# A change to a kernel

A Trainium2 kernel in Tile. Each change is traced through the code before it is run; then its result is given, and at the end why.

## The inputs

From the reference program:

~~~python
D_MODEL = 1024
BATCH = 1
SEQ = 1024
DEPTH = 1
MLA_HEADS = 4
QK_NOPE_DIM = 128
QK_ROPE_DIM = 64
QK_DIM = QK_NOPE_DIM + QK_ROPE_DIM
V_HEAD_DIM = 128
Q_LORA_RANK = 512
KV_LORA_RANK = 256
MLA_WIDTH = MLA_HEADS * V_HEAD_DIM
ROPE_THETA = 10000.0
Q_BLOCK = 128
POOL_WINDOWS = (2, 4, 8, 16)
POOL_GROUPS = len(POOL_WINDOWS)
POOL_WIDTH = D_MODEL - MLA_WIDTH
POOL_GROUP_DIM = POOL_WIDTH // POOL_GROUPS
MIX_WIDTH = MLA_WIDTH + POOL_WIDTH
IN_SPLITS = (Q_LORA_RANK, KV_LORA_RANK, QK_ROPE_DIM, MLA_WIDTH, POOL_WIDTH, POOL_WIDTH)
IN_WIDTH = sum(IN_SPLITS)
RMS_EPS = 1e-6
LN_EPS = 1e-5
kernel_name = "hybrid_mla_multiscale_pool_deepnorm"
_drawn_inputs = setup_inputs
def setup_inputs(seed: int = 0) -> dict:
    key = jax.random.key(seed)
    ks = jax.random.split(key, 12)
    beta = (8.0 * DEPTH) ** -0.25
    nrm = jax.random.normal
    return {
        "x": nrm(ks[0], (BATCH, SEQ, D_MODEL), jnp.float32),
        "positions": jnp.broadcast_to(jnp.arange(SEQ, dtype=jnp.int32), (BATCH, SEQ)),
        "w_in": nrm(ks[1], (D_MODEL, IN_WIDTH), jnp.float32) * D_MODEL ** -0.5,
        "q_norm_g": 1.0 + 0.05 * nrm(ks[2], (Q_LORA_RANK,), jnp.float32),
        "w_uq": nrm(ks[3], (Q_LORA_RANK, MLA_HEADS * QK_DIM), jnp.float32) * Q_LORA_RANK ** -0.5,
        "kv_norm_g": 1.0 + 0.05 * nrm(ks[4], (KV_LORA_RANK,), jnp.float32),
        "w_ukv": nrm(ks[5], (KV_LORA_RANK, MLA_HEADS * (QK_NOPE_DIM + V_HEAD_DIM)), jnp.float32) * KV_LORA_RANK ** -0.5,
        "pool_w": nrm(ks[6], (POOL_GROUPS, POOL_GROUP_DIM, POOL_GROUP_DIM), jnp.float32) * POOL_GROUP_DIM ** -0.5,
        "pool_scale": 1.0 + 0.1 * nrm(ks[7], (POOL_WIDTH,), jnp.float32),
        "w_out": nrm(ks[8], (MIX_WIDTH, D_MODEL), jnp.float32) * (MIX_WIDTH ** -0.5) * beta,
        "ln_g": 1.0 + 0.05 * nrm(ks[9], (DEPTH, D_MODEL), jnp.float32),
        "ln_b": 0.02 * nrm(ks[10], (DEPTH, D_MODEL), jnp.float32),
    }
def setup_inputs(seed=0):
    import zlib
    import numpy as np
    out = dict(_drawn_inputs(seed))
    spreads = {}
    factors = {'q_norm_g': 8.0, 'kv_norm_g': 8.0, 'pool_scale': 3.105, 'ln_b': 2.924}
    for name, (base, spread) in spreads.items():
        noise = np.random.default_rng([zlib.crc32(name.encode()), seed]).standard_normal(out[name].shape)
        drawn = base * np.exp(spread * noise) if base else spread * noise
        out[name] = __import__('jax').numpy.asarray(drawn.astype(out[name].dtype))
    for name, factor in factors.items():
        out[name] = (out[name] * factor).astype(out[name].dtype)
    return out
~~~

## The kernel

This version passes the check below. Parts that the changes do not touch are left out, as marked.

~~~python
import heapq
from contextlib import ExitStack
from fractions import Fraction
import concourse.bass as bass
import concourse.tile as tile
from concourse import mybir
BF16 = mybir.dt.bfloat16
F32 = mybir.dt.float32
F32R = mybir.dt.float32r
I32 = mybir.dt.int32
AF = mybir.ActivationFunctionType
ALU = mybir.AluOpType
AX = mybir.AxisListType
P = 128
S = 1024
KD = 8
NH = 4
NB = S // P
SCALE = 192.0 ** -0.5
ALPHA = 2.0 ** 0.25
RMS_EPS = 1e-6
LN_EPS = 1e-5
NEG = -(2.0 ** 120)
PI = 3.14159265358979
WINDOWS = (2, 4, 8, 16)
N_BIG = 41
N_F32 = 13
LOADED = 18700.0
SCRATCH = 1024
UNIT_ORDER = (2, 3, 4, 0, 6, 5, 1, 7)
SIDE_AT = (9, 12, 16, 28, 20, 22, 29)
TAIL = (0, 320, 512, 768, 1024)
LAG = 3
PS_KINDS = {
# ... lines 35 to 38 left out
C_ID, C_ONE, C_INV, C_CNT, C_HALF, C_END = 0, 128, 256, 257, 272, 280
C_MASK, C_ALL = 280, 408
def two_pi_parts():
    digits = "3.14159265358979323846264338327950288419716939937510582097494459230781640628620899"
    pi = Fraction(digits.replace(".", "")) / 10 ** (len(digits) - 2)
    rest, parts = 1 / (2 * pi), []
    for _ in range(5):
        e = 0
        while rest * Fraction(2) ** e < 2 ** 11:
            e += 1
        part = Fraction(int(rest * Fraction(2) ** e)) / Fraction(2) ** e
        parts.append(float(part))
        rest -= part
    return parts
INV_2PI = two_pi_parts()
class Op:
    pass
class Issue:
    def __init__(self, plan, eng, real):
        self.plan, self.eng, self.real = plan, eng, real
    def __getattr__(self, method):
        def note(*args, **kw):
            self.plan.note(self.eng, method, getattr(self.real, method), args, kw)
        return note
class Planner:
    ENGINES = ("tensor", "vector", "scalar", "gpsimd", "sync")
    LAT = {
# ... lines 66 to 68 left out
    def __init__(self, nc, tc, plan):
        self.tc, self.plan = tc, plan
        self.ops, self.access, self.pool_of, self.pools, self.avail = [], {}, {}, {}, {}
        self.preset, self.tracked, self.static = {}, set(), None
        for e in self.ENGINES:
            setattr(self, e, Issue(self, e, getattr(nc, e)))
    def tile(self, pool, kind, count, shape, dt):
        names = self.pools.setdefault(kind, (count, []))[1]
        k = len(names)
        if self.plan is None:
            tag = f"plan{shape[1]}" if kind in PS_KINDS else kind
            t = pool.tile(shape, dt, tag=tag, bufs=1, name=f"{kind}_{k}")
        elif kind in PS_KINDS:
            b = PS_KINDS[kind][1][self.plan["slot"][kind, k]]
            t = pool.tile([P, 2, 512] if b < 2 else [P, 512], dt, tag=f"place{b}", bufs=1, name=f"{kind}_{k}")
            if b < 2 and len(shape) == 2:
                t = t[:, 0, :]
        elif kind == "f":
            t = self.static[self.plan["slot"][kind, k]]
        else:
            t = pool.tile(shape, dt, tag=f"{kind}_{self.plan['slot'][kind, k]}", bufs=1, name=f"{kind}_{k}")
        names.append(t.tensor.name)
        self.pool_of[t.tensor.name] = kind
        return t
    @staticmethod
    def cols(ap):
        n = 1
        for _, c in ap.ap[1:]:
            n *= c
        return n
    @staticmethod
    def region(ap):
        row = 1
        for d in ap.tensor.shape[1:]:
            row *= d
        if bass.MemoryType.PSUM in str(ap.space):
            return ap.tensor.name, 0, P, 0, row
        p0, c0 = divmod(ap.offset, row)
        return ap.tensor.name, p0, p0 + ap.ap[0][1], c0, c0 + 1 + sum((n - 1) * st for st, n in ap.ap[1:])
# ... lines 108 to 170 left out
    def schedule(self, t0):
# ... lines 172 to 189 left out
        bank = [t0] * 6
        queue = {k: sorted((t for t in names if t in first), key=first.get) for k, (_, names) in self.pools.items()}
        slot = {t: q for t, (_, q) in self.preset.items()}
        free = dict.fromkeys(self.ENGINES, t0)
        waiting = {e: [o for o in ops if o.eng == e and not o.open] for e in self.ENGINES}
        dma_free, table = LOADED, None
        def fresh(o):
            return sorted((t for t in o.tiles if t in self.pool_of and t not in slot), key=first.get)
        def place(k):
            c = [(bank[b], q) for q, b in enumerate(PS_KINDS[k][1]) if bank[b] is not None]
            return min(c) if c else None
# ... lines 201 to 221 left out
        for _ in ops:
# ... lines 223 to 255 left out
            for q in follow[o.i]:
# ... lines 257 to 262 left out
                if not q.open:
                    waiting[q.eng].append(q)
        return {
            "end": max(o.end for o in ops),
# ... lines 267 to 269 left out
    def issue(self):
        last = {}
        for _, o in sorted(zip(self.plan["start"], self.ops), key=lambda x: (x[0], x[1].i)):
            fn, args, kw = o.call
            ins = fn(*args, **kw).ins
            if o.eng in last:
                self.tc.add_manual_dep(
                    ins, last[o.eng],
                    mybir.DependencyInfo(mybir.DependencyClass.NoSync, mybir.DependencyReason.DATA),
                    reason="planned order",
                )
            last[o.eng] = ins.name
class Acc:
    def __init__(self, tiles):
        self.tiles = tiles
        if len(tiles) == 1:
            self.parts = [(tiles[0].rearrange("p a b -> p (a b)"), slice(0, 1024))]
        else:
            self.parts = [(tiles[0], slice(0, 512)), (tiles[1], slice(512, 1024))]
        self.banks = [(self.bank(n), slice(n * 512, n * 512 + 512)) for n in range(2)]
    def bank(self, n):
        return self.tiles[0][:, n, :] if len(self.tiles) == 1 else self.tiles[n]
class Layer:
    def __init__(self, ctx, tc, d, out, plans):
        self.tc, self.nc, self.d, self.out, self.plans = tc, tc.nc, d, out, plans
        c = ctx.enter_context(tc.tile_pool(name="const", bufs=1))
        man = ctx.enter_context(tc.tile_pool(name="man", bufs=1))
        self.cst = c.tile([P, C_END], F32, name="cst")
        self.prm = c.tile([P, 10], F32, name="prm")
        self.pp = c.tile([93, 2, 11], I32, name="pp")
        self.cmp = c.tile([93, 11], F32, name="cmp")
        self.viol = c.tile([93, 1], F32, name="viol")
        self.flag = c.tile([1, 1], I32, name="flag")
        self.warm = c.tile([P, 256], BF16, name="warm")
        self.one = c.tile([93, 1], F32, name="one")
        self.maskf = c.tile([P, 128], F32, name="maskf")
        self.small = c.tile([P, 96], F32, name="small")
        self.stats = c.tile([P, 36], F32, name="stats")
        self.ones_r = c.tile([P, 128], F32R, name="ones_r")
        self.r_parts = c.tile([P, 8], F32R, name="r_parts")
        self.lohi = c.tile([P, 2, 8], F32, name="lohi")
        self.m = [man.tile([P, S], F32, name=f"m{i}") for i in range(N_F32)]
        dram = ctx.enter_context(tc.tile_pool(name="spill", bufs=1, space=bass.MemoryType.DRAM))
        self.silu_d = [dram.tile([P, S], F32, name=f"silu_d{i}") for i in range(4)]
        self.yb_d = [dram.tile([P, S], F32, name=f"yb_d{i}") for i in range(4)]
        cst = self.cst
        self.ident = cst[:, C_ID : C_ID + 128]
        self.ones = cst[:, C_ONE : C_ONE + 128]
        self.inv = cst[:, C_INV : C_INV + 1]
        self.cnt = cst[:, C_CNT : C_CNT + 15]
        self.half = cst[:, C_HALF : C_HALF + 8]
    def start(self):
        nc, d, m = self.nc, self.d, self.m
        nc.sync.dma_start(self.pp, d["pos_pair"].rearrange("a p t -> p a t"))
        for k in range(KD):
            nc.sync.dma_start(m[8 + k // 2][:, (k % 2) * 512 : (k % 2) * 512 + 512], d["w_ga"][k])
            for c in [slice(0, 512), slice(512, 1024)] if k == 0 else [slice(0, 1024)]:
                nc.sync.dma_start(m[k][:, c], d["xt"][k][:, c])
        nc.sync.dma_start(self.cst, d["consts"][:, :C_END])
        nc.sync.dma_start(self.prm, d["params"])
        nc.sync.dma_start(self.maskf, d["consts"][:, C_END:C_ALL])
        nc.vector.memset(self.warm, 0.0)
        nc.vector.memset(self.one, 1.0)
        nc.vector.tensor_tensor(out=self.cmp, in0=self.pp[:, 0, :], in1=self.pp[:, 1, :], op=ALU.is_ge)
        nc.vector.tensor_reduce(out=self.viol, in_=self.cmp, axis=AX.X, op=ALU.add)
        with self.tc.tile_pool(name="psf", bufs=1, space=bass.MemoryType.PSUM) as pf:
            wu = pf.tile([P, 256], F32, name="warmup")
            for _ in range(8):
                nc.tensor.matmul(wu, self.warm[:, 0:128], self.warm, start=True, stop=True)
            ps = pf.tile([1, 1], F32, name="psflag")
            nc.tensor.matmul(ps, self.viol, self.one, start=True, stop=True)
            nc.vector.tensor_copy(self.flag, ps)
        return nc.values_load(self.flag[0:1, 0:1], min_val=0, max_val=1023)
    def sub(self, o, a, b):
        self.E.vector.tensor_tensor(out=o, in0=a, in1=b, op=ALU.subtract)
    def mul(self, o, a, b):
        self.E.vector.tensor_tensor(out=o, in0=a, in1=b, op=ALU.mult)
    def add(self, o, a, b):
        self.E.vector.tensor_tensor(out=o, in0=a, in1=b, op=ALU.add)
    def low(self, lo, src, hi, pool=False):
        eng = self.E.gpsimd if pool else self.E.vector
        eng.tensor_tensor(out=lo, in0=src, in1=hi.bitcast(F32), op=ALU.subtract)
    def split(self, h, l, src, pool=False):
        self.E.scalar.copy(h, src)
        self.low(l, src, h, pool)
    def split_acc(self, h, l, acc):
        for f, c in acc.parts:
            self.E.scalar.copy(h[:, c], f)
            self.low(l[:, c], f, h[:, c])
    def T(self, dt=F32R):
        return self.E.tile(self.big, "b", N_BIG, [P, S], dt)
    def F(self):
        return self.E.tile(None if self.plans else self.big, "f", N_F32, [P, S], F32)
    def acc(self):
        if self.stage == 1:
            return Acc([self.E.tile(self.ps, "x2", 1, [P, 2, 512], F32)])
        self.n_acc += 1
        if self.n_acc % 2:
            return Acc([self.E.tile(self.ps, "ap"[self.stage // 2] + "2", 2, [P, 2, 512], F32)])
        return Acc([self.bank(), self.bank()])
    def bank(self):
        kind = ("a1", "x1", "p1")[self.stage]
        return self.E.tile(self.ps, kind, len(PS_KINDS[kind][1]), [P, 512], F32)
    def mm(self, acc, w, x, nk, wk):
        for k in range(nk):
            for s, (a, b) in enumerate(((w[0], x[0][k]), (w[0], x[1][k]), (w[1], x[0][k]))):
                for n in range(2):
                    self.E.tensor.matmul(
                        acc.bank(n), a[:, wk(k)], b[:, n * 512 : n * 512 + 512],
                        start=(k == 0 and s == 0), stop=(k == nk - 1 and s == 2),
                    )
    def run(self, ctx, full):
        tc = self.tc
        tag = "full" if full else "fast"
        self.E = Planner(self.nc, tc, self.plans and self.plans[full])
        self.big = ctx.enter_context(tc.tile_pool(name=f"big_{tag}", bufs=1))
        self.ps = ctx.enter_context(tc.tile_pool(name=f"ps_{tag}", bufs=1, space=bass.MemoryType.PSUM))
        self.n_acc = self.stage = 0
        self.full = full
        E, m = self.E, self.m
        if self.plans:
            E.static = m
        E.tracked = {t.tensor.name for t in self.silu_d + self.yb_d}
        for i in range(12):
            E.preset[m[i].tensor.name] = ("f", i)
            E.pool_of[m[i].tensor.name] = "f"
        for k in range(KD):
            E.avail[m[k].tensor.name] = [(0, 512, 5100.0 + 1960.0 * k), (512, 1024, 5700.0 + 1960.0 * k)]
            if k:
                E.avail[m[k].tensor.name] = [(0, 1024, 7000.0 + 1960.0 * k)]
            E.avail.setdefault(m[8 + k // 2].tensor.name, []).append(
                ((k % 2) * 512, (k % 2) * 512 + 512, 4250.0 if k == 0 else 5750.0 + 1960.0 * k)
            )
        for t in (self.cst, self.prm):
            E.avail[t.tensor.name] = [(0, 1 << 20, 23500.0)]
        self.in_projection()
        self.up_projections()
        self.attention()
        self.out_projection()
        if self.plans is None:
            self.plan = self.E.schedule(4100.0)
        else:
            self.E.issue()
    PAIRS = (("u0", "g0"), ("u1", "g1"), ("u2", "g2"), ("u3", "g3"), ("q0", "q1"), ("q2", "q3"), ("kv0", "kv1"))
    W_IN = [n for p in PAIRS for n in p]
    def load(self, src):
        t = self.F()[:, : src.shape[1]]
        self.E.sync.dma_start(t, src)
        return t
    def load_split(self, src):
        raw, t = self.load(src), (self.T(), self.T())
        self.split(*t, raw)
        return t
    def load_pair(self, i):
        if i < len(self.PAIRS):
            self.raw[i] = [self.load(self.d["w_in"][self.W_IN.index(n)]) for n in self.PAIRS[i]]
    def prepare(self, i):
        if i >= len(self.PAIRS):
            return
        ra, rb = self.raw.pop(i)
        lo, hi = slice(0, 512), slice(512, 1024)
        h1, l1 = self.T(), self.T()
        self.split(h1, l1, ra)
        s12, s34 = self.F(), self.F()
        self.add(s12[:, lo], rb[:, lo], rb[:, hi])
        self.sub(s12[:, hi], s12[:, lo], ra[:, lo])
        self.sub(s34[:, lo], ra[:, lo], rb[:, lo])
        self.sub(s34[:, hi], ra[:, hi], s12[:, hi])
        h2, l2 = self.T(), self.T()
        self.split(h2, l2, s12)
        t = self.T()
        self.split(t[:, lo], t[:, hi], rb[:, hi])
        h3, l3 = self.T(), self.T()
        self.split(h3, l3, s34)
        self.left[i] = {
            "a11": (h1[:, lo], l1[:, lo]), "a12": (h1[:, hi], l1[:, hi]), "a22": (t[:, lo], t[:, hi]),
            "s1": (h2[:, lo], l2[:, lo]), "s2": (h2[:, hi], l2[:, hi]),
            "s3": (h3[:, lo], l3[:, lo]), "s4": (h3[:, hi], l3[:, hi]),
        }
    def multiply(self, i):
        E, left, right = self.E, self.left.pop(i), self.right
        def product(bank, a, b, first=True):
            for k in range(4):
                for s, (p, q) in enumerate(((0, 0), (0, 1), (1, 0))):
                    E.tensor.matmul(
                        bank, left[a][p][:, k * 128 : k * 128 + 128], right[b][k][q],
                        start=(first and k == 0 and s == 0), stop=(k == 3 and s == 2), skip_group_check=not first,
                    )
        c1, c2, t1, t2 = (self.F() for _ in range(4))
        lo, hi = slice(0, 512), slice(512, 1024)
        x, v = self.bank(), self.bank()
        product(x, "a11", "b11")
        E.scalar.copy(t1[:, lo], x)
        product(v, "a12", "b21")
        self.add(c1[:, lo], v, t1[:, lo])
        product(x, "s2", "t2", False)
        E.scalar.copy(t1[:, hi], x)
        y = self.bank()
        product(y, "s1", "t1")
        E.scalar.copy(t2[:, lo], y)
        product(x, "s3", "t3", False)
        E.scalar.copy(t2[:, hi], x)
        self.add(c2[:, hi], t2[:, hi], t2[:, lo])
        v = self.bank()
        product(v, "a22", "t4")
        self.sub(c2[:, lo], t2[:, hi], v)
        product(y, "s4", "b22", False)
        self.add(c1[:, hi], y, t1[:, hi])
        return c1, c2
    def right_sums(self):
        lo, hi = slice(0, 512), slice(512, 1024)
        m, right = self.m, self.right
        def put(name, j, raw):
            h, l = self.T(), self.T()
            self.split(h, l, raw)
            right.setdefault(name, []).extend((h[:, c], l[:, c]) for c in (lo, hi))
        for j in range(2):
            r1, r2, r3 = self.F(), self.F(), self.F()
            for i, c in enumerate((lo, hi)):
                a, b = m[2 * j + i], m[4 + 2 * j + i]
                self.sub(r1[:, c], a[:, hi], a[:, lo])
                self.sub(r2[:, c], b[:, hi], r1[:, c])
                self.sub(r3[:, c], b[:, hi], a[:, hi])
            put("t2", j, r2)
            put("t1", j, r1)
            put("t3", j, r3)
            for i, c in enumerate((lo, hi)):
                self.sub(r2[:, c], r2[:, c], m[4 + 2 * j + i][:, lo])
            put("t4", j, r2)
    def gate_a(self):
        E, m = self.E, self.m
        E.scalar.copy(self.cmp[:1, 0:1], self.one[:1, :])
        ga = [self.acc() for _ in range(4)]
        for _ in range(5):
            E.tensor.matmul(ga[3].bank(1)[:, 0:256], self.warm[:, 0:128], self.warm, start=True, stop=True)
        self.xs = []
        for k in range(KD):
            if k < 4 and k % 2 == 0:
                halves = [(self.T(), self.T()) for _ in range(2)]
            elif k >= 4:
                t = (self.T(), self.T())
            if k < 4:
                c = slice((k % 2) * 512, (k % 2) * 512 + 512)
                self.xs.append([(h[:, c], l[:, c]) for h, l in halves])
            else:
                self.xs.append([tuple(x[:, n * 512 : n * 512 + 512] for x in t) for n in range(2)])
            if k % 2 == 0:
                gh, gl = self.T(), self.T()
            c = slice((k % 2) * 512, (k % 2) * 512 + 512)
            raw = m[8 + k // 2][:, c]
            (E.scalar.copy if k else E.vector.tensor_copy)(gh[:, c], raw)
            if k < 4:
                for n, (h, l) in enumerate(self.xs[k]):
                    src = m[k][:, n * 512 : n * 512 + 512]
                    (E.vector.tensor_copy if k == 0 else E.scalar.copy)(h, src)
                for n, (h, l) in enumerate(self.xs[k]):
                    self.low(l, m[k][:, n * 512 : n * 512 + 512], h)
            else:
                self.split(*t, m[k])
            self.low(gl[:, c], raw, gh[:, c])
            def mm(j, s, banks=(0, 1)):
                w, x = ((gh, 0), (gh, 1), (gl, 0))[s]
                c0 = c.start + j * 128
                for n in banks:
                    E.tensor.matmul(
                        ga[j].bank(n), w[:, c0 : c0 + 128], self.xs[k][n][x],
                        start=(k == 0 and s == 0), stop=(k == KD - 1 and s == 2),
                    )
            if k == 0:
                for n in range(2):
                    for j in range(4):
                        mm(j, 0, (n,))
                for s in (1, 2):
                    for j in range(4):
                        mm(j, s)
            elif k < KD - 1:
                for s in range(3):
                    for j in range(4):
                        mm(j, s)
            else:
                for j in range(4):
                    for s in range(3):
                        mm(j, s)
        xs = self.xs
        self.right = {
            "b11": [xs[k][0] for k in range(4)], "b21": [xs[k][0] for k in range(4, 8)],
            "b22": [xs[k][1] for k in range(4, 8)],
        }
        E.vector.tensor_copy(self.ones_r, self.ones)
        kr = self.load(self.d["w_kr"])
        self.w_kr = self.T()
        tv = self.w_kr.rearrange("p (k c) -> p k c", k=8)
        r = kr.rearrange("p (k c) -> p k c", k=8)
        E.scalar.copy(tv[:, :, 0:64], r)
        self.low(tv[:, :, 64:128], r, tv[:, :, 0:64])
        self.right_sums()
        self.load_pair(0)
        self.prepare(0)
        self.load_pair(1)
        for j in range(4):
            t = self.F()
            for f, c in ga[j].parts:
                E.scalar.activation(t[:, c], f, AF.Silu)
            E.sync.dma_start(self.silu_d[j], t)
    def k_rope_raw(self):
        acc, kt = self.acc(), self.F()
        for k in range(KD):
            for s in range(2):
                for b in range(2):
                    self.E.tensor.matmul(
                        acc.bank(b), self.w_kr[:, k * 128 : k * 128 + 128], self.xs[k][b][s],
                        start=(k == 0 and s == 0), stop=(k == KD - 1 and s == 1),
                    )
        for f, c in acc.parts:
            self.E.scalar.copy(kt[0:64, c], f[64:128, :])
            self.add(kt[0:64, c], f[0:64, :], kt[0:64, c])
        self.kt = kt
    def tables(self):
        E = self.E
        pi = self.F()
        posi, ints = pi[:, 0:256].bitcast(I32), pi[:, 256:512].bitcast(I32)
        for c in range(4):
            E.sync.dma_start(
                posi[32 * c : 32 * c + 32, :], self.d["pos"][:, 256 * c : 256 * c + 256].partition_broadcast(32)
            )
        w = self.F()
        ang, fr, turns, turn = (w[:, 256 * i : 256 * i + 256] for i in range(4))
        hl = self.T()
        ah, al = hl[:, 0:256], hl[:, 256:512]
        E.vector.tensor_copy(fr, posi)
        E.vector.tensor_scalar(out=ang, in0=fr, scalar1=self.inv, scalar2=None, op0=ALU.mult)
        E.vector.tensor_copy(ah, ang)
        self.low(al, ang, ah)
        first = True
        for c in INV_2PI:
            for a in (ah.bitcast(F32), al.bitcast(F32)):
                E.vector.tensor_scalar(out=ints, in0=a, scalar1=c, scalar2=None, op0=ALU.mult)
                E.vector.scalar_tensor_tensor(
                    out=turns if first else fr, in0=a, scalar=c, in1=ints, op0=ALU.mult, op1=ALU.subtract
                )
                if not first:
                    self.add(turns, turns, fr)
                first = False
        sc = self.sc = pi[:, 512:1024]
        for off, o in ((0.0, 0), (0.25, 256)):
            E.vector.tensor_scalar(out=turn, in0=turns, scalar1=off, scalar2=None, op0=ALU.add)
            E.vector.tensor_copy(ints, turn)
            self.sub(fr, turn, ints)
            E.vector.tensor_scalar(out=fr, in0=fr, scalar1=-0.4999999, scalar2=0.4999999, op0=ALU.max, op1=ALU.min)
            E.scalar.activation(sc[:, o : o + 256], fr, AF.Sin, scale=2.0 * PI)
    def spread(self):
        E, sc = self.E, self.sc
        self.cos4, self.sin4 = self.F(), self.F()
        for c in range(4):
            for r in range(4):
                for t, o in ((self.sin4, 0), (self.cos4, 256)):
                    E.sync.dma_start(
                        t[32 * r : 32 * r + 32, 256 * c : 256 * c + 256], sc[32 * c : 32 * c + 32, o : o + 256]
                    )
    def rstd(self, squares, inv_n, dst, mult=None):
        E, tmp = self.E, self.small[:, 80:88]
        h, l, own = self.T(), self.T(), self.F()
        self.split(h, l, squares)
        acc = self.acc()
# ... lines 634 to 644 left out
        E.vector.tensor_reduce(out=tmp, in_=own.rearrange("p (b c) -> p b c", c=128), axis=AX.X, op=ALU.add)
        E.vector.tensor_scalar(out=tmp, in0=tmp, scalar1=inv_n, scalar2=RMS_EPS, op0=ALU.mult, op1=ALU.add)
        E.gpsimd.tensor_tensor(out=dst, in0=tmp, in1=self.half, op=ALU.pow)
# ... lines 648 to 663 left out
        E, acc = self.E, self.acc()
# ... lines 665 to 680 left out
    def k_rope(self):
        kt, ka, kb = self.kt, self.F(), self.F()
# ... lines 683 to 691 left out
        for t in self.kk:
            self.E.sync.dma_start(t[64:128, :].bitcast(F32), t[0:64, :].bitcast(F32))
    def pool_window(self, g):
        E, small = self.E, self.small
        w, u = WINDOWS[g], self.u[g]
        cur, step = u, 1
        bufs = [self.F() for _ in range(1 if w == 2 else 2)]
        i = 0
        while step < w:
            o = bufs[i % 2]
            i += 1
            self.add(o[:, step:], cur[:, step:], cur[:, : S - step])
            E.gpsimd.tensor_copy(o[:, :step], cur[:, :step])
            cur, step = o, step * 2
        pl = self.F()
        E.vector.scalar_tensor_tensor(out=pl, in0=cur, scalar=1.0 / w, in1=u, op0=ALU.mult, op1=ALU.subtract)
        head = small[:, 16 : 16 + w - 1]
        self.mul(head, cur[:, : w - 1], self.cnt[:, : w - 1])
        self.sub(pl[:, : w - 1], head, u[:, : w - 1])
        self.pooled[g] = (self.T(), self.T())
        self.split(*self.pooled[g], pl)
    def pool_mix(self, g):
        acc = self.acc()
        h, l = self.pooled[g]
        self.mm(acc, self.wpool, ([h], [l]), 1, lambda k: slice(g * 128, g * 128 + 128))
        y = self.silu_b.pop(g)
        for f, c in acc.parts:
            self.E.vector.scalar_tensor_tensor(
                out=y[:, c], in0=f, scalar=self.prm[:, 6 + g : 7 + g], in1=y[:, c], op0=ALU.mult, op1=ALU.mult,
            )
        self.E.sync.dma_start(self.yb_d[g], y)
    def split_queries(self):
        E, prm = self.E, self.prm
        self.cq = ([], [])
        self.q_sq, sq = self.F(), self.F()
        for j in range(4):
            h, l = self.T(), self.T()
            self.cq[0].append(h)
            self.cq[1].append(l)
            g, raw = prm[:, j : j + 1], self.q_raw[j]
            E.scalar.activation(h, raw, AF.Identity, scale=g)
            E.vector.scalar_tensor_tensor(
                out=l, in0=raw, scalar=g, in1=h.bitcast(F32), op0=ALU.mult, op1=ALU.subtract
            )
            E.scalar.activation(sq if j else self.q_sq, raw, AF.Square)
            if j:
                self.add(self.q_sq, sq, self.q_sq)
    def in_projection(self):
        E = self.E
        self.u, self.silu_b, self.pooled, self.kv_raw, self.q_raw = {}, {}, {}, {}, {}
        self.right, self.left, self.raw = {}, {}, {}
        self.gate_a()
        self.stage = 1
        self.k_rope_raw()
        wp = self.T()
        self.wpool = (wp[:, 0:512], wp[:, 512:1024])
        self.split(*self.wpool, self.load(self.d["pool_w"]))
        for i, (n, _) in enumerate(self.PAIRS):
            self.load_pair(i + 2)
            self.prepare(i + 1)
            c1, c2 = self.multiply(i)
            if n[0] == "u":
                self.u[i] = c1
                self.silu_b[i] = c2
                E.scalar.activation(c2, c2, AF.Silu)
                self.pool_window(i)
            elif n[0] == "q":
                self.q_raw[int(n[1])], self.q_raw[int(n[1]) + 1] = c1, c2
            else:
                self.kv_raw = (c1, c2)
            if 1 <= i <= 4:
                self.pool_mix(i - 1)
            if i == 3:
                self.tables()
            if i == 5:
                self.split_queries()
                self.spread()
        self.kv_sq, sq = self.F(), self.F()
        E.scalar.activation(self.kv_sq, self.kv_raw[0], AF.Square)
        E.scalar.activation(sq, self.kv_raw[1], AF.Square)
        self.add(self.kv_sq, self.kv_sq, sq)
        self.stage = 2
    def up_projections(self):
        E = self.E
        w = {0: self.load_split(self.d["w_uq"][1])}
        self.q, self.k = [], []
        def uq(acc, w, j):
            o = (j % 2) * 512
            self.mm(acc, w, self.cq, 4, lambda k: slice(o + k * 128, o + k * 128 + 128))
        def head(h):
            acc = self.acc()
            uq(acc, w[h // 2], h)
            self.q.append((self.T(), self.T()))
            self.split_acc(*self.q[h], acc)
        w[1] = self.load_split(self.d["w_uq"][2])
        head(0)
        self.kv_norm_a()
        w_r = self.load_split(self.d["w_uq"][0])
        head(1)
        self.kv_norm_b()
        t1, t2 = self.acc(), self.acc()
        uq(t1, w_r, 0)
        uq(t2, w_r, 1)
        ra, rb, rc, rd = (self.F() for _ in range(4))
        cos4, sin4 = self.cos4, self.sin4
        for f, c in t1.parts:
            self.mul(ra[:, c], f, cos4[:, c])
            self.mul(rc[:, c], f, sin4[:, c])
        for f, c in t2.parts:
            self.mul(rb[:, c], f, sin4[:, c])
            self.mul(rd[:, c], f, cos4[:, c])
        self.sub(ra, ra, rb)
        self.add(rc, rc, rd)
        parts = []
        for r in (ra, rc):
            parts.append((self.T(), self.T()))
            self.split(*parts[-1], r)
        self.k_rope()
        w_uk = self.load_split(self.d["w_uk"])
        self.qs = [self.T() for _ in range(NH)]
        for h in range(NH):
            for i, t in enumerate((parts[0][0], parts[1][0], parts[0][1], parts[1][1])):
                E.sync.dma_start(
                    self.qs[h][32 * i : 32 * i + 32, :].bitcast(F32), t[32 * h : 32 * h + 32, :].bitcast(F32)
                )
        head(2)
        self.r_q = self.small[:, 8:16]
        self.rstd(self.q_sq, 1.0 / 512, self.r_q, SCALE)
        head(3)
        self.w_uv = self.load_split(self.d["w_uv"])
        for h in range(NH):
            acc = self.acc()
            self.mm(acc, w_uk, self.ck, 2, lambda k: slice(h * 256 + k * 128, h * 256 + k * 128 + 128))
            self.k.append((self.T(), self.T()))
            self.split_acc(*self.k[h], acc)
        self.v = [(self.T(), self.T()) for _ in range(NH)]
        self.silu_a = [self.F() for _ in range(NH)]
        for h in range(NH):
            E.sync.dma_start(self.silu_a[h], self.silu_d[h])
    def v_tile(self, t):
        E, acc = self.E, self.acc()
# ... lines 833 to 842 left out
        for p, (f, _) in enumerate(acc.parts):
# ... lines 844 to 853 left out
    def attention(self):
        E, small, full = self.E, self.small, self.full
# ... lines 856 to 861 left out
        if full:
# ... lines 863 to 866 left out
            pc = E.tile(self.big, "pc", 1, [P, 3, 8], I32)
# ... lines 868 to 872 left out
        def nblocks(i):
            return NB if full else i + 1
        def scores(t):
# ... lines 876 to 878 left out
            W = max(nk // chunks, 256)
            if chunks == 1:
                ps = self.bank().rearrange("p (a b) -> p a b", a=1)
            else:
                ps = E.tile(self.ps, "p2", 2, [P, 2, 512], F32)
# ... lines 884 to 916 left out
        def normalize(t):
            nk, c4, pr = state[t][2], slice(t % 4, t % 4 + 1), prs[t]
            E.vector.reciprocal(out=rinv[:, c4], in_=rsum[:, c4])
            E.gpsimd.tensor_scalar(
                out=pr[:, :nk], in0=pr[:, :nk], scalar1=rinv[:, c4], scalar2=1.0, op0=ALU.mult, op1=ALU.mult
            )
# ... lines 923 to 970 left out
        N = len(units)
# ... lines 972 to 1009 left out
    def pt_tile(self, pt, key):
        if key not in pt:
            pt[key] = (self.T(), self.T())
        return pt[key]
    WO_ORDER = (4, 5, 6, 7, 0, 1, 2, 3)
    def yb_split(self, g, pool=False):
        y = self.load(self.yb_d[g])
        self.yb[g] = (self.T(), self.T())
        self.split(*self.yb[g], y, pool)
    def wo_split(self, n, pool=False):
        k = self.WO_ORDER[n]
        raw = self.load(self.d["w_out"][k])
        self.wo[k] = (self.T(), self.T())
        self.split(*self.wo[k], raw, pool)
    def out_mm(self, parts, s, n):
        k = self.WO_ORDER[n]
        a, w = self.ya[k] if k < 4 else self.yb[k - 4], self.wo[k]
        for q, (i, j) in enumerate(((0, 0), (0, 1), (1, 0))):
            for f, c in parts:
                self.E.tensor.matmul(
                    f, a[i][:, s * 128 : s * 128 + 128], w[j][:, c],
                    start=(n == 0 and q == 0), stop=(n == 7 and q == 2),
                )
    def norm(self, s, parts, tail=False):
        E, small, ln_g, ln_b = self.E, self.small, self.ln_g, self.ln_b
        z, o = self.xs.pop(s), self.F()
        b0 = 48 + 16 * (s % 2)
        mv, rs = small[:, b0 : b0 + 2], small[:, b0 + 2 : b0 + 3]
        stats = self.stats[:, 18 * (s % 2) : 18 * (s % 2) + 18]
# ... lines 1039 to 1044 left out
        E.vector.bn_aggr(out=mv, in_=stats[:, : 6 * i])
        E.vector.tensor_scalar(out=rs, in0=mv[:, 1:2], scalar1=LN_EPS, scalar2=None, op0=ALU.add)
        E.gpsimd.tensor_tensor(out=rs, in0=rs, in1=self.half[:, 0:1], op=ALU.pow)
        def center(c):
            E.vector.scalar_tensor_tensor(
                out=z[:, c], in0=o[:, c], scalar=mv[:, 0:1], in1=ln_g[:, c], op0=ALU.subtract, op1=ALU.mult
            )
        def scale(c, pool=False):
            if pool:
                E.scalar.activation(o[:, c], z[:, c], AF.Identity, scale=rs)
                E.gpsimd.tensor_tensor(out=o[:, c], in0=o[:, c], in1=ln_b[:, c], op=ALU.add)
            else:
                E.vector.scalar_tensor_tensor(
                    out=o[:, c], in0=z[:, c], scalar=rs, in1=ln_b[:, c], op0=ALU.mult, op1=ALU.add
                )
            E.sync.dma_start(self.out[s * 128 : s * 128 + 128, c], o[:, c])
# ... lines 1061 to 1072 left out
    def out_projection(self):
        E = self.E
# ... lines 1075 to 1077 left out
        self.xs = {}
        def x_load(s):
            if s < NB:
                self.xs[s] = self.load(self.d["x"][s * 128 : s * 128 + 128, :])
        for s in range(3):
            x_load(s)
        accs = [self.acc() for _ in range(4)]
# ... lines 1085 to 1092 left out
        for s in range(4, NB):
# ... lines 1094 to 1099 left out
            else:
# ... lines 1101 to 1105 left out
                self.norm(s, parts, tail=True)
def plan(parts, full):
    tc, d, out = parts
    tc.__enter__()
    layer = Layer(ExitStack(), tc, d, out, None)
    layer.run(ExitStack(), full)
    return layer.plan
def program(tc, d, out, build, mode="both"):
    plans = {full: plan(build(), full) for full in (False, True) if mode == "both" or full == (mode == "full")}
    with ExitStack() as ctx:
        layer = Layer(ctx, tc, d, out, plans)
        drops = layer.start()
        if mode != "both":
            with ExitStack() as c:
                layer.run(c, mode == "full")
            return
        with tc.If(drops < 1) as rising:
            with ExitStack() as c:
                layer.run(c, False)
        with rising.Else():
            with ExitStack() as c:
                layer.run(c, True)
def constants():
    import jax.numpy as jnp
    import numpy as np
    c = np.zeros((P, C_ALL), np.float32)
    c[:, C_ID : C_ID + 128] = np.eye(P)
    c[:, C_ONE : C_ONE + 128] = 1.0
    freq = np.asarray(10000.0 ** (-jnp.arange(32, dtype=jnp.float32) / 32))
    c[:, C_INV] = np.tile(freq, 4)
    c[:, C_CNT : C_CNT + 15] = 1.0 / np.arange(1, 16)
    c[:, C_HALF : C_HALF + 8] = -0.5
    c[:, C_MASK : C_MASK + 128] = np.where(np.arange(P)[:, None] >= np.arange(P)[None, :], 0.0, NEG)
    return c
def layouts(inp):
    import numpy as np
    A = {k: np.asarray(v) for k, v in inp.items()}
    C = np.ascontiguousarray
    x = A["x"][0]
    pos = A["positions"]
    w = A["w_in"]
    def blocks(w, k):
        return w.reshape(k, P, -1).transpose(1, 0, 2).reshape(P, -1)
    base = {"q": 0, "kv": 512, "u": 1344, "g": 1856}
    tiles = []
    for n in Layer.W_IN:
        c0 = base[n.rstrip("0123")] + 128 * int(n[-1])
        tiles.append(blocks(w[:, c0 : c0 + 128], KD))
    uq = A["w_uq"].reshape(512, NH, 192)
    t1 = uq[:, :, 128:160].reshape(512, 128)
    t2 = uq[:, :, 160:192].reshape(512, 128)
    uqt = [blocks(t, 4) for t in [t1, t2] + [uq[:, h, :128] for h in range(NH)]]
    ukv = A["w_ukv"].reshape(256, NH, 256)
    p = pos[0]
    return {
        "xt": C(x.T.reshape(KD, P, S)),
        "x": C(x),
        "w_ga": C(w[:, 832:1344].reshape(KD, P, 512)),
        "w_in": C(np.stack(tiles)),
        "w_kr": C(blocks(w[:, 768:832], KD)),
        "w_uq": C(np.stack([np.concatenate(uqt[2 * i : 2 * i + 2], 1) for i in range(3)])),
        "w_uk": C(np.concatenate([blocks(ukv[:, h, :128], 2) for h in range(NH)], 1)),
        "w_uv": C(blocks(ukv[:, :, 128:].reshape(256, 512), 2)),
        "pool_w": C(A["pool_w"].transpose(1, 0, 2).reshape(P, 512)),
        "w_out": C(A["w_out"].reshape(KD, P, S)),
        "params": C(np.concatenate([
            A["q_norm_g"].reshape(4, P).T, A["kv_norm_g"].reshape(2, P).T, A["pool_scale"].reshape(4, P).T], 1)),
        "ln": C(np.concatenate([A["ln_g"], A["ln_b"]], 0)),
        "pos": C(pos),
        "pos_pair": C(np.stack([p[:-1].reshape(93, 11), p[1:].reshape(93, 11)])),
        "pos_col": C(p.reshape(NB, P).T),
        "consts": constants(),
    }
def kernel(**inputs):
# ... lines 1180 to 1184 left out
    def build():
        nc = _bacc.Bacc("TRN2", target_bir_lowering=False, num_devices=1, dynamic_dma_scratch_size=SCRATCH)
        d = {
            k: nc.dram_tensor(k, v.shape, _mybir.dt.from_np(v.dtype), kind="ExternalInput").ap()
            for k, v in arrays.items()
        }
        out = nc.dram_tensor("out", (S, 1024), F32, kind="ExternalOutput").ap()
        return _tile.TileContext(nc), d, out
# ... lines 1193 to 1195 left out
    r = _run(tc.nc, [arrays], core_ids=[0])
    return r.results[0]["out"].reshape(1, S, 1024)
~~~

## The check

Each version is built for the chip and then run in the instruction-level simulator with its race detector on. The run must end, and the outputs must be finite and agree with the reference within bounds. A version can fail by a data race, a semaphore race, a deadlock, NaN or inf, wrong values, a read of memory that it has not written, or a refusal by the build. The simulator fills memory that was never written with NaN and refuses most reads of bytes that still belong to an earlier tile. Tile gives a tile its slot at its first write; tiles of one tag take their slots in the order in which the code first writes them, while other ready work may be reordered; a deadlock over slots is found when the kernel is built. The race detector takes semaphore waits and drains, with what follows from them, as order. Queue order serves between TensorE's matmuls and transposes, except in the row-tile case below; on another engine it does not order a compute instruction's write after an earlier compute instruction's read, whatever the distance. It also counts as data races, when nothing orders them, two engines on one PSUM bank and 32-partition quadrant, reads included; two matmuls from different row tiles of one tiling mode into one bank and quadrant; and two Pool instructions in which different Q7 cores both read or both write the same 16 partitions, the cores being counted from each operand's start partition. A wait on an engine's compute instruction covers its earlier compute instructions. Most reads of SBUF or PSUM bytes last written under another tensor's name are refused, padding included.

## Change 1, to the kernel above

~~~diff
--- before.py
+++ after.py
@@ -25,7 +25,7 @@
 WINDOWS = (2, 4, 8, 16)
 N_BIG = 41
 N_F32 = 13
-LOADED = 18700.0
+LOADED = 18300.0
 SCRATCH = 1024
 UNIT_ORDER = (2, 3, 4, 0, 6, 5, 1, 7)
 SIDE_AT = (9, 12, 16, 28, 20, 22, 29)
@@ -320,11 +320,14 @@
         self.half = cst[:, C_HALF : C_HALF + 8]
     def start(self):
         nc, d, m = self.nc, self.d, self.m
+        for c in (slice(0, 512), slice(512, 1024)):
+            nc.scalar.dma_start(m[0][:, c], d["xt"][0][:, c])
+        nc.scalar.copy(self.cmp[:1, 0:1], self.cmp[:1, 1:2])
         nc.sync.dma_start(self.pp, d["pos_pair"].rearrange("a p t -> p a t"))
         for k in range(KD):
-            nc.sync.dma_start(m[8 + k // 2][:, (k % 2) * 512 : (k % 2) * 512 + 512], d["w_ga"][k])
-            for c in [slice(0, 512), slice(512, 1024)] if k == 0 else [slice(0, 1024)]:
-                nc.sync.dma_start(m[k][:, c], d["xt"][k][:, c])
+            nc.sync.dma_start(self.w_first(k), d["w_ga"][k])
+            if k:
+                nc.sync.dma_start(m[k], d["xt"][k])
         nc.sync.dma_start(self.cst, d["consts"][:, :C_END])
         nc.sync.dma_start(self.prm, d["params"])
         nc.sync.dma_start(self.maskf, d["consts"][:, C_END:C_ALL])
@@ -334,12 +337,16 @@
         nc.vector.tensor_reduce(out=self.viol, in_=self.cmp, axis=AX.X, op=ALU.add)
         with self.tc.tile_pool(name="psf", bufs=1, space=bass.MemoryType.PSUM) as pf:
             wu = pf.tile([P, 256], F32, name="warmup")
-            for _ in range(8):
+            for _ in range(12):
                 nc.tensor.matmul(wu, self.warm[:, 0:128], self.warm, start=True, stop=True)
             ps = pf.tile([1, 1], F32, name="psflag")
             nc.tensor.matmul(ps, self.viol, self.one, start=True, stop=True)
+            for _ in range(3):
+                nc.tensor.matmul(wu, self.warm[:, 0:128], self.warm, start=True, stop=True)
             nc.vector.tensor_copy(self.flag, ps)
         return nc.values_load(self.flag[0:1, 0:1], min_val=0, max_val=1023)
+    def w_first(self, k):
+        return self.m[8 + k // 3][:, (k % 3) * 320 : (k % 3) * 320 + 320]
     def sub(self, o, a, b):
         self.E.vector.tensor_tensor(out=o, in0=a, in1=b, op=ALU.subtract)
     def mul(self, o, a, b):
@@ -390,18 +397,17 @@
         if self.plans:
             E.static = m
         E.tracked = {t.tensor.name for t in self.silu_d + self.yb_d}
-        for i in range(12):
+        for i in range(11):
             E.preset[m[i].tensor.name] = ("f", i)
             E.pool_of[m[i].tensor.name] = "f"
         for k in range(KD):
-            E.avail[m[k].tensor.name] = [(0, 512, 5100.0 + 1960.0 * k), (512, 1024, 5700.0 + 1960.0 * k)]
-            if k:
-                E.avail[m[k].tensor.name] = [(0, 1024, 7000.0 + 1960.0 * k)]
-            E.avail.setdefault(m[8 + k // 2].tensor.name, []).append(
-                ((k % 2) * 512, (k % 2) * 512 + 512, 4250.0 if k == 0 else 5750.0 + 1960.0 * k)
+            E.avail[m[k].tensor.name] = [(0, 1024, 5600.0 + 1720.0 * k)]
+            E.avail.setdefault(m[8 + k // 3].tensor.name, []).append(
+                ((k % 3) * 320, (k % 3) * 320 + 320, 4700.0 if k < 2 else 4600.0 + 1720.0 * k)
             )
+        E.avail[m[0].tensor.name] = [(0, 512, 4700.0), (512, 1024, 5400.0)]
         for t in (self.cst, self.prm):
-            E.avail[t.tensor.name] = [(0, 1 << 20, 23500.0)]
+            E.avail[t.tensor.name] = [(0, 1 << 20, 22500.0)]
         self.in_projection()
         self.up_projections()
         self.attention()
@@ -410,7 +416,7 @@
             self.plan = self.E.schedule(4100.0)
         else:
             self.E.issue()
-    PAIRS = (("u0", "g0"), ("u1", "g1"), ("u2", "g2"), ("u3", "g3"), ("q0", "q1"), ("q2", "q3"), ("kv0", "kv1"))
+    PAIRS = (("a2", "a3"), ("u0", "g0"), ("u1", "g1"), ("u2", "g2"), ("u3", "g3"), ("q0", "q1"), ("q2", "q3"), ("kv0", "kv1"))
     W_IN = [n for p in PAIRS for n in p]
     def load(self, src):
         t = self.F()[:, : src.shape[1]]
@@ -462,8 +468,14 @@
         E.scalar.copy(t1[:, lo], x)
         product(v, "a12", "b21")
         self.add(c1[:, lo], v, t1[:, lo])
+        if i == 0:
+            y = self.bank()
+            product(y, "s4", "b22")
+            E.scalar.copy(c1[:, hi], y)
         product(x, "s2", "t2", False)
         E.scalar.copy(t1[:, hi], x)
+        if i == 0:
+            self.add(t1[:, hi], t1[:, hi], c1[:, hi])
         y = self.bank()
         product(y, "s1", "t1")
         E.scalar.copy(t2[:, lo], y)
@@ -473,6 +485,9 @@
         v = self.bank()
         product(v, "a22", "t4")
         self.sub(c2[:, lo], t2[:, hi], v)
+        if i == 0:
+            self.add(c1[:, hi], t2[:, lo], t1[:, hi])
+            return c1, c2
         product(y, "s4", "b22", False)
         self.add(c1[:, hi], y, t1[:, hi])
         return c1, c2
@@ -498,10 +513,9 @@
             put("t4", j, r2)
     def gate_a(self):
         E, m = self.E, self.m
-        E.scalar.copy(self.cmp[:1, 0:1], self.one[:1, :])
-        ga = [self.acc() for _ in range(4)]
-        for _ in range(5):
-            E.tensor.matmul(ga[3].bank(1)[:, 0:256], self.warm[:, 0:128], self.warm, start=True, stop=True)
+        accs = [self.acc() for _ in range(3)]
+        for _ in range(2):
+            E.tensor.matmul(accs[1].bank(1)[:, 0:256], self.warm[:, 0:128], self.warm, start=True, stop=True)
         self.xs = []
         for k in range(KD):
             if k < 4 and k % 2 == 0:
@@ -513,77 +527,63 @@
                 self.xs.append([(h[:, c], l[:, c]) for h, l in halves])
             else:
                 self.xs.append([tuple(x[:, n * 512 : n * 512 + 512] for x in t) for n in range(2)])
-            if k % 2 == 0:
-                gh, gl = self.T(), self.T()
-            c = slice((k % 2) * 512, (k % 2) * 512 + 512)
-            raw = m[8 + k // 2][:, c]
-            (E.scalar.copy if k else E.vector.tensor_copy)(gh[:, c], raw)
-            if k < 4:
+            w = self.T()
+            raw, wh, wl = self.w_first(k), w[:, 0:320], w[:, 320:640]
+            if k == 0:
+                E.vector.tensor_copy(wh, raw)
                 for n, (h, l) in enumerate(self.xs[k]):
-                    src = m[k][:, n * 512 : n * 512 + 512]
-                    (E.vector.tensor_copy if k == 0 else E.scalar.copy)(h, src)
-                for n, (h, l) in enumerate(self.xs[k]):
-                    self.low(l, m[k][:, n * 512 : n * 512 + 512], h)
+                    E.scalar.copy(h, m[k][:, n * 512 : n * 512 + 512])
+                self.low(self.xs[k][0][1], m[k][:, 0:512], self.xs[k][0][0])
+                self.low(wl, raw, wh)
+                self.low(self.xs[k][1][1], m[k][:, 512:1024], self.xs[k][1][0])
             else:
-                self.split(*t, m[k])
-            self.low(gl[:, c], raw, gh[:, c])
-            def mm(j, s, banks=(0, 1)):
-                w, x = ((gh, 0), (gh, 1), (gl, 0))[s]
-                c0 = c.start + j * 128
-                for n in banks:
-                    E.tensor.matmul(
-                        ga[j].bank(n), w[:, c0 : c0 + 128], self.xs[k][n][x],
-                        start=(k == 0 and s == 0), stop=(k == KD - 1 and s == 2),
-                    )
+                E.scalar.copy(wh, raw)
+                if k < 4:
+                    for n, (h, l) in enumerate(self.xs[k]):
+                        E.scalar.copy(h, m[k][:, n * 512 : n * 512 + 512])
+                    self.low(wl, raw, wh)
+                    for n, (h, l) in enumerate(self.xs[k]):
+                        self.low(l, m[k][:, n * 512 : n * 512 + 512], h)
+                else:
+                    self.low(wl, raw, wh)
+                    self.split(*t, m[k])
+            narrow = w[:, 0:640].rearrange("p (a c) -> p a c", a=2)[:, :, 256:320]
+            def mm(j, s, n):
+                if j == 2:
+                    a, x, last = narrow, s, 1
+                else:
+                    a, x, last = (wh, wh, wl)[s][:, j * 128 : j * 128 + 128], (0, 1, 0)[s], 2
+                E.tensor.matmul(
+                    accs[j].bank(n), a, self.xs[k][n][x],
+                    start=(k == 0 and s == 0), stop=(k == KD - 1 and s == last),
+                )
             if k == 0:
-                for n in range(2):
-                    for j in range(4):
-                        mm(j, 0, (n,))
-                for s in (1, 2):
-                    for j in range(4):
-                        mm(j, s)
-            elif k < KD - 1:
-                for s in range(3):
-                    for j in range(4):
-                        mm(j, s)
+                steps = [(j, 0, 0) for j in (0, 1)] + [(j, 0, 1) for j in (0, 1)] + [(j, 1, 0) for j in (0, 1)]
+                steps += [(j, 2, n) for n in range(2) for j in (0, 1)] + [(2, 0, n) for n in range(2)]
+                steps += [(2, 1, 0)] + [(j, 1, 1) for j in (0, 1, 2)]
             else:
-                for j in range(4):
-                    for s in range(3):
-                        mm(j, s)
+                steps = [(j, s, n) for s in range(3) for j in (0, 1, 2) if j < 2 or s < 2 for n in range(2)]
+            for step in steps:
+                mm(*step)
         xs = self.xs
         self.right = {
             "b11": [xs[k][0] for k in range(4)], "b21": [xs[k][0] for k in range(4, 8)],
             "b22": [xs[k][1] for k in range(4, 8)],
         }
         E.vector.tensor_copy(self.ones_r, self.ones)
-        kr = self.load(self.d["w_kr"])
-        self.w_kr = self.T()
-        tv = self.w_kr.rearrange("p (k c) -> p k c", k=8)
-        r = kr.rearrange("p (k c) -> p k c", k=8)
-        E.scalar.copy(tv[:, :, 0:64], r)
-        self.low(tv[:, :, 64:128], r, tv[:, :, 0:64])
-        self.right_sums()
         self.load_pair(0)
         self.prepare(0)
+        self.right_sums()
         self.load_pair(1)
-        for j in range(4):
+        for j in range(2):
             t = self.F()
-            for f, c in ga[j].parts:
+            for f, c in accs[j].parts:
                 E.scalar.activation(t[:, c], f, AF.Silu)
             E.sync.dma_start(self.silu_d[j], t)
-    def k_rope_raw(self):
-        acc, kt = self.acc(), self.F()
-        for k in range(KD):
-            for s in range(2):
-                for b in range(2):
-                    self.E.tensor.matmul(
-                        acc.bank(b), self.w_kr[:, k * 128 : k * 128 + 128], self.xs[k][b][s],
-                        start=(k == 0 and s == 0), stop=(k == KD - 1 and s == 1),
-                    )
-        for f, c in acc.parts:
-            self.E.scalar.copy(kt[0:64, c], f[64:128, :])
-            self.add(kt[0:64, c], f[0:64, :], kt[0:64, c])
-        self.kt = kt
+        self.kt = self.F()
+        for f, c in accs[2].parts:
+            E.scalar.copy(self.kt[0:64, c], f[64:128, :])
+            self.add(self.kt[0:64, c], f[0:64, :], self.kt[0:64, c])
     def tables(self):
         E = self.E
         pi = self.F()
@@ -742,7 +742,6 @@
         self.right, self.left, self.raw = {}, {}, {}
         self.gate_a()
         self.stage = 1
-        self.k_rope_raw()
         wp = self.T()
         self.wpool = (wp[:, 0:512], wp[:, 512:1024])
         self.split(*self.wpool, self.load(self.d["pool_w"]))
@@ -750,20 +749,24 @@
             self.load_pair(i + 2)
             self.prepare(i + 1)
             c1, c2 = self.multiply(i)
-            if n[0] == "u":
-                self.u[i] = c1
-                self.silu_b[i] = c2
+            if n[0] == "a":
+                for j, c in ((2, c1), (3, c2)):
+                    E.scalar.activation(c, c, AF.Silu)
+                    E.sync.dma_start(self.silu_d[j], c)
+            elif n[0] == "u":
+                self.u[i - 1] = c1
+                self.silu_b[i - 1] = c2
                 E.scalar.activation(c2, c2, AF.Silu)
-                self.pool_window(i)
+                self.pool_window(i - 1)
             elif n[0] == "q":
                 self.q_raw[int(n[1])], self.q_raw[int(n[1]) + 1] = c1, c2
             else:
                 self.kv_raw = (c1, c2)
-            if 1 <= i <= 4:
-                self.pool_mix(i - 1)
-            if i == 3:
+            if 2 <= i <= 5:
+                self.pool_mix(i - 2)
+            if i == 4:
                 self.tables()
-            if i == 5:
+            if i == 6:
                 self.split_queries()
                 self.spread()
         self.kv_sq, sq = self.F(), self.F()
@@ -1146,7 +1149,7 @@
     w = A["w_in"]
     def blocks(w, k):
         return w.reshape(k, P, -1).transpose(1, 0, 2).reshape(P, -1)
-    base = {"q": 0, "kv": 512, "u": 1344, "g": 1856}
+    base = {"q": 0, "kv": 512, "a": 832, "u": 1344, "g": 1856}
     tiles = []
     for n in Layer.W_IN:
         c0 = base[n.rstrip("0123")] + 128 * int(n[-1])
@@ -1160,9 +1163,8 @@
     return {
         "xt": C(x.T.reshape(KD, P, S)),
         "x": C(x),
-        "w_ga": C(w[:, 832:1344].reshape(KD, P, 512)),
+        "w_ga": C(np.concatenate([w[:, 832:1088], w[:, 768:832]], 1).reshape(KD, P, 320)),
         "w_in": C(np.stack(tiles)),
-        "w_kr": C(blocks(w[:, 768:832], KD)),
         "w_uq": C(np.stack([np.concatenate(uqt[2 * i : 2 * i + 2], 1) for i in range(3)])),
         "w_uk": C(np.concatenate([blocks(ukv[:, h, :128], 2) for h in range(NH)], 1)),
         "w_uv": C(blocks(ukv[:, :, 128:].reshape(256, 512), 2)),
~~~

### Trace

1. The hunks, in order.
   - `LOADED` goes from 18700 to 18300, which is planner timing.
   - `start` moves the two `m[0]` loads to the scalar queue. It adds `nc.scalar.copy(self.cmp[:1, 0:1], self.cmp[:1, 1:2])`, takes weights through `w_first`, and adds warm-up matmuls into `wu`.
   - `w_first` puts 320-column pieces in `m[8..10]`.
   - `run` presets 11 tiles and changes `avail` times.
   - `PAIRS` gains `("a2","a3")` at the front.
   - `multiply` gets a special order for i == 0, with one more bank.
   - `gate_a` uses 3 accumulators, one `w` tile per k, and `narrow` as the k_rope operand. `right_sums` moves after `prepare(0)`.
   - `k_rope_raw` is removed, and `kt` is filled from `accs[2]`.
   - `in_projection` shifts its indices by one.
   - `layouts` changes `base` and `w_ga`, and drops `w_kr`.

2. Weight staging. For k=0, `m[8][:, 0:320]`; k=2, `m[8][:, 640:960]`; k=3, `m[9][:, 0:320]`; k=7, 7//3=2 and 7%3=1, so `m[10][:, 320:640]`. All lie inside 1024 columns, and no two overlap. The DRAM piece is `w[:, 832:1088]` (256) plus `w[:, 768:832]` (64), which is 320 wide and matches. `m[11]` is no longer loaded in `start`, and `range(11)` leaves it to the planner. Each staged byte is written before the copy that reads it.

3. Is `m[0]` still loaded whole? The scalar-queue loop writes 0:512 and 512:1024, and the sync loop skips k=0 with `if k:`. The dependency tracker covers both halves. The Trainium skill, in its page "DMA: Bandwidth & Descriptors", allows plain HWDGE copies from ACT. Closed.

4. The added scalar copy. It reads `self.cmp[:1, 1:2]`, four bytes of partition 0, and writes `cmp[0, 0]`. Which instruction has written `cmp` by then? `self.cmp` comes from `c.tile([93, 11], F32, name="cmp")`, with no fill in `__init__` as printed. The first writer in `start` is `nc.vector.tensor_tensor(out=self.cmp, in0=self.pp[:, 0, :], ...)`, which comes after the copy in program order, following the sync DMAs and the memsets. The only statements before the copy are the two DMAs into `m[0]`. The tracker follows program order, so the vector compare waits for the copy (read before write, and write after write) and cannot supply its data.

5. Does an earlier writer exist under another name? The planning passes run on other `build()` contexts and never call `start`. In the real program nothing precedes `start` except tile declarations, and a declaration writes nothing. The removed line `E.scalar.copy(self.cmp[:1, 0:1], self.one[:1, :])` read `one`, which had been memset. So the new source is never-written memory. The NaN it would carry to `cmp[0, 0]` is later overwritten by the compare, which covers all 11 columns, so no output takes it. The read itself remains.

6. Other `start` changes. Twelve matmuls go to `wu`, then the `ps` matmul, then three more to `wu`, each with start and stop. `wu` and `ps` are separate tiles, and PSUM tiles are padded to one bank, so the copy of `ps` does not share a bank with the trailing warm-ups. Closed.

7. `gate_a` accumulators. At stage 0, `n_acc` is 1, 2, 3: a pair tile, two single banks, a pair tile. `accs[1].bank(1)` is a single bank, and its warm-up values are overwritten by `start` at k=0. The k=0 step list has j=0,1 with s=0, 1 and 2 on both n, and j=2 with s=0 and 1 on both n: 12+4=16 matmuls, each bank's s=0 first. At k=7, `last` is 2 for j<2 and 1 for j=2, so each group closes.

8. `narrow` is `[P, 2, 64]`, hi columns 256:320 and lo columns 576:640, so 128 stationary columns. Output rows 0:64 carry the hi weight and 64:128 the lo weight, each with x hi (s=0) and x lo (s=1). The old packed `w_kr` gave the same rows, and the final add uses `f[64:128]` and `f[0:64]`. Later dims step along the partition, so the pattern fits the page "SBUF — State Buffer". Values agree. Whether the builder accepts a stationary operand of two free dims is not shown.

9. `multiply` for i=0. Let U2 = a11·b11 + s2·t2 and V = s1·t1. `c1[:, hi]` first gets s4·b22, `t1[:, hi]` becomes U2 + s4·b22, and `c1[:, hi]` ends as V + U2 + s4·b22. That equals the old `y + t1[:, hi]`. Each add has at most one PSUM input. `c2` is untouched.

10. Index shift. `a` at i=0 covers columns 832+256=1088 to 1344, and silu goes to `silu_d[2]` and `silu_d[3]`. `u` is at i=1..4 with keys 0..3. `pool_mix(i - 2)` at i=2..5 follows `pool_window`. q2 and q3 are at i=6, before `split_queries`. kv is at i=7. `load_pair` and `prepare` guard on `len(self.PAIRS)`. All keys exist before use.

11. Tile counts. Live `T` tiles after `gate_a` are 16 for x, 7 for `prepare(0)` and 16 for `right_sums`, 39 of 41, with the eight `w` tiles released after their matmuls. `prepare(1)` waits for releases, as `multiply(0)` needs none of its tiles. The stage 2 `acc` parity flips, since 3 rather than 4 came before; users go through `parts` and `bank`. `schedule` is partly left out, so the plan's slot order cannot be settled here.

12. Weighing. The arithmetic and layout changes come out consistent. The copy in `start` runs ahead of the compare on every schedule and reads `cmp[0, 1]`, which no instruction has written. It is the earliest fault and a certain one. A refusal over the stationary pattern or a planner failure is only possible. The forecast is a stop on a read of never-written memory.

Verdict before the run: it reads memory that it has not written, or goes out of bounds (chance of passing: 8 in 100).

### Result

The version was refused by the build.

~~~text
AssertionError: matmul: the stationary operand (lhsT) lowers to [[1024, 128], [320, 2], [1, 64]], which must be a [K, M] pattern with exactly one free dimension (got 3 dims including the partition dim); slice or rearrange lhsT so its free dims merge (the compiler back end: "RHS AP can only have one free dimension")
  line 1197, in kernel: program(tc, d, out, build)
  line 1127, in program: layer.run(c, False)
  line 418, in run: self.E.issue()
  line 274, in issue: ins = fn(*args, **kw).ins
~~~

## Trying a fix

The build refuses `lhsT` lowered to [[1024, 128], [320, 2], [1, 64]]: 1024 is the row of `w`, and the other pairs are two free dimensions. That is `narrow`: its hi half is columns 256:320 and its lo half 576:640, 320 apart, so they cannot merge. The line that sets it off is the `rearrange` for `narrow`. A repair can make the halves adjacent: lo rope at 320:384, lo gate at 384:640, and `narrow` the plain slice 256:384. Reordering `w_ga` alone cannot do that while hi and lo share one order. A second fault, found in steps 4 and 5, stands in `start`: the scalar copy reads unwritten `cmp[:1, 1:2]`. It should read `one`, filled before it.

~~~diff
--- before.py
+++ after.py
@@ -323,5 +323,6 @@
         for c in (slice(0, 512), slice(512, 1024)):
             nc.scalar.dma_start(m[0][:, c], d["xt"][0][:, c])
-        nc.scalar.copy(self.cmp[:1, 0:1], self.cmp[:1, 1:2])
+        nc.vector.memset(self.one, 1.0)
+        nc.scalar.copy(self.cmp[:1, 0:1], self.one[:1, :])
         nc.sync.dma_start(self.pp, d["pos_pair"].rearrange("a p t -> p a t"))
         for k in range(KD):
@@ -333,5 +334,4 @@
         nc.sync.dma_start(self.maskf, d["consts"][:, C_END:C_ALL])
         nc.vector.memset(self.warm, 0.0)
-        nc.vector.memset(self.one, 1.0)
         nc.vector.tensor_tensor(out=self.cmp, in0=self.pp[:, 0, :], in1=self.pp[:, 1, :], op=ALU.is_ge)
         nc.vector.tensor_reduce(out=self.viol, in_=self.cmp, axis=AX.X, op=ALU.add)
@@ -529,5 +529,9 @@
                 self.xs.append([tuple(x[:, n * 512 : n * 512 + 512] for x in t) for n in range(2)])
             w = self.T()
-            raw, wh, wl = self.w_first(k), w[:, 0:320], w[:, 320:640]
+            raw, wh, wl = self.w_first(k), w[:, 0:320], w[:, 384:640]
+            narrow = w[:, 256:384]
+            def low_w():
+                self.low(wl, raw[:, 0:256], wh[:, 0:256])
+                self.low(narrow[:, 64:128], raw[:, 256:320], wh[:, 256:320])
             if k == 0:
                 E.vector.tensor_copy(wh, raw)
@@ -535,5 +539,5 @@
                     E.scalar.copy(h, m[k][:, n * 512 : n * 512 + 512])
                 self.low(self.xs[k][0][1], m[k][:, 0:512], self.xs[k][0][0])
-                self.low(wl, raw, wh)
+                low_w()
                 self.low(self.xs[k][1][1], m[k][:, 512:1024], self.xs[k][1][0])
             else:
@@ -542,11 +546,10 @@
                     for n, (h, l) in enumerate(self.xs[k]):
                         E.scalar.copy(h, m[k][:, n * 512 : n * 512 + 512])
-                    self.low(wl, raw, wh)
+                    low_w()
                     for n, (h, l) in enumerate(self.xs[k]):
                         self.low(l, m[k][:, n * 512 : n * 512 + 512], h)
                 else:
-                    self.low(wl, raw, wh)
+                    low_w()
                     self.split(*t, m[k])
-            narrow = w[:, 0:640].rearrange("p (a c) -> p a c", a=2)[:, :, 256:320]
             def mm(j, s, n):
                 if j == 2:
~~~

`narrow` becomes one run of 128 columns, hi in 0:64 and lo in 64:128, so output rows keep their meaning. Gate slices stay inside `wh` and the 256-wide `wl`, and both pieces of lo are written before use. The copy in `start` reads a memset tile and the compare later overwrites its output. Eight extra vector subtractions alter the plan, while tile counts stay the same. The main risk is a slot deadlock or race that the refusal hid. Chance of passing: 82 in 100.

The patched version passed the check.

The pass confirms that a `narrow` of one contiguous run is accepted and that values, slots and order hold in the simulator; the patched version was not run on a chip. The patch cures the refusal. It gives up the single subtraction into `wl`, now two, and the copy in `start` that needed no memset before it, and it keeps the rest of the change. The `start` hunk was not run alone, so the pass does not prove that it was needed. Rope halves written side by side in a tile of their own would also meet the rule for the operand, but that version was not run.

## Why change 1 failed

The rule comes from the build's own message: a matmul's stationary operand has the partition dimension and one free dimension. Two free dimensions of count above 1 merge only if the outer step equals the inner count times the inner step. Before the change, `self.w_kr[:, k * 128 : k * 128 + 128]` met the rule, since each k's high and low parts lay side by side.

On a chip. The build refuses this version, so no program exists and nothing reaches a chip.

The trace in hindsight. Step 8 left the question of two free dims open, and step 12 ranked it "only possible", though the step and count were already in hand. The removed `k_rope_raw` was the hint: it passed a plain slice.

Step 12 also called the `cmp` read "the earliest fault". A build refusal comes before any simulated read, and the traceback shows that the build went past `start`. That read was never run as a fault of its own. The patched version does not have it, since its copy reads `self.one` after the memset.

Step 11's 39 live tiles is too high. For k below 4, `right` takes only `xs[k][0]`, so the four tiles of `halves[1]` have no reader after the `gate_a` matmuls. That leaves 35.

To carry over. When a change builds a matmul's stationary operand by rearrange and slice, write out its steps and counts and check that the free dims of count above 1 merge into one, which needs the outer step to equal the inner step times the inner count. A rank of build refusals and run-time faults should put the refusal first.
